# A change to a kernel

A Trainium2 kernel in Tile. Each change is traced through the code before it is run; then its result is given, and at the end why.

## The inputs

From the reference program:

~~~python
D_MODEL = 2048
BATCH = 1
SEQ = 256
DEPTH = 1
CTX_LEN = 256
GRID_W = 64
HEAD_DIM = D_MODEL // 16
N_HEADS_A = 8
N_KV_A = 2
GQA_GROUP = N_HEADS_A // N_KV_A
WINDOW = 128
BLOCK = 128
N_HEADS_B = 8
NB_ROWS = 8
NB_COLS = 16
D_FF = ((8 * D_MODEL // 3 + 255) // 256) * 256
CONV_W = 3
ROPE_BASE = 10000.0
EPS = 1e-6
NEG_INF = -1e30
W_QA = N_HEADS_A * HEAD_DIM
W_KA = N_KV_A * HEAD_DIM
W_B = N_HEADS_B * HEAD_DIM
SPLIT_WIDTHS = (W_QA, W_KA, W_KA, W_B, W_B, W_B, D_MODEL, D_MODEL)
SPLIT_POINTS = tuple(sum(SPLIT_WIDTHS[:i + 1]) for i in range(len(SPLIT_WIDTHS) - 1))
D_IN = sum(SPLIT_WIDTHS)
kernel_name = 'hybrid_dit_window_gqa_natten_convffn'
_drawn_inputs = setup_inputs
def setup_inputs(seed: int = 0) -> dict:
    key = jax.random.key(seed)
    ks = jax.random.split(key, 20)
    def nrm(k, shape, scale):
        return jax.random.normal(k, shape, jnp.float32) * scale
    def gain(k):
        return 1.0 + nrm(k, (DEPTH, D_MODEL), 0.05)
    return {
        'x': nrm(ks[0], (BATCH, SEQ, D_MODEL), 1.0),
        'c': nrm(ks[1], (BATCH, D_MODEL), 1.0),
        'ctx': nrm(ks[2], (BATCH, CTX_LEN, D_MODEL), 1.0),
        'c_ctx': nrm(ks[3], (D_MODEL,), 1.0),
        'w_mod': nrm(ks[4], (DEPTH, D_MODEL, 6 * D_MODEL), D_MODEL ** -0.5),
        'b_mod': nrm(ks[5], (DEPTH, 6 * D_MODEL), 0.01),
        'g_attn_pre': gain(ks[6]),
        'g_attn_post': gain(ks[7]),
        'g_ffn_pre': gain(ks[8]),
        'g_ffn_post': gain(ks[9]),
        'w_in': nrm(ks[10], (DEPTH, D_MODEL, D_IN), D_MODEL ** -0.5),
        'sink_a': nrm(ks[11], (DEPTH, N_HEADS_A), 1.0),
        'rpb_b': nrm(ks[12], (DEPTH, N_HEADS_B, 2 * NB_ROWS - 1, 2 * NB_COLS - 1), 0.5),
        'w_br_a': nrm(ks[13], (DEPTH, W_QA, D_MODEL), W_QA ** -0.5),
        'w_br_b': nrm(ks[14], (DEPTH, W_B, D_MODEL), W_B ** -0.5),
        'w_o': nrm(ks[15], (DEPTH, D_MODEL, D_MODEL), D_MODEL ** -0.5),
        'w_up': nrm(ks[16], (DEPTH, D_MODEL, 2 * D_FF), D_MODEL ** -0.5),
        'conv_w': nrm(ks[17], (DEPTH, CONV_W, 2 * D_FF), CONV_W ** -0.5),
        'conv_b': nrm(ks[18], (DEPTH, 2 * D_FF), 0.01),
        'w_down': nrm(ks[19], (DEPTH, D_FF, D_MODEL), D_FF ** -0.5),
    }
def setup_inputs(seed=0):
    import zlib
    import numpy as np
    out = dict(_drawn_inputs(seed))
    spreads = {}
    factors = {'b_mod': 2.933, 'sink_a': 8.0, 'conv_b': 8.0}
    for name, (base, spread) in spreads.items():
        noise = np.random.default_rng([zlib.crc32(name.encode()), seed]).standard_normal(out[name].shape)
        drawn = base * np.exp(spread * noise) if base else spread * noise
        out[name] = jnp.asarray(drawn.astype(out[name].dtype))
    for name, factor in factors.items():
        out[name] = (out[name] * factor).astype(out[name].dtype)
    return out
~~~

## The kernel

This version passes the check below. Parts that the changes do not touch are left out, as marked.

~~~python
from contextlib import ExitStack
import numpy as np
import concourse.bass as bass
import concourse.tile as tile
from concourse import mybir
from concourse._compat import with_exitstack
from concourse.masks import make_identity
F32 = mybir.dt.float32
F32R = mybir.dt.float32r
AF = mybir.ActivationFunctionType
ALU = mybir.AluOpType
P = 128
D = 2048
KT = D // P
S = 256
L = 256
T2 = S + L
HD = 128
NHA, NKVA, NHB = 8, 2, 8
GRP = NHA // NKVA
DFF = 5632
FT = DFF // P
NMOD = 96
EPS = 1e-6
NEG = -1e30
SCALE = HD ** -0.5
C_BMOD = 0
C_GPRE1 = 96
C_GPOST1 = 112
C_GPRE2 = 128
C_GPOST2 = 144
C_CW = 160
C_CB = C_CW + 3 * 2 * FT
C_SINK = C_CB + 2 * FT
NCOL = C_SINK + NHA
B_V = 0
B_Q = 10
B_BR = B_Q + 16
B_WO = B_BR + 48
B_UP = B_WO + 16
B_DN = B_UP + 88
NBLK = B_DN + 44
NK1 = 6
NK2 = NKVA + NHB - NK1
KW = (NKVA + NHB) * P
@with_exitstack
def layer_kernel(ctx, tc, xc, xt, ccol, crow, wm_sc, wm_sh, wm_b, cols, wk, ws, rope, mask_a, bias_b, out):
    nc = tc.nc
    sync = nc.sync
    cp = ctx.enter_context(tc.tile_pool(name="cp", bufs=1))
    wp = ctx.enter_context(tc.tile_pool(name="wp", bufs=2))
    up = ctx.enter_context(tc.tile_pool(name="up", bufs=2))
    ps = ctx.enter_context(tc.tile_pool(name="ps", bufs=1, space=bass.MemoryType.PSUM))
    def acc(name):
        return ps.tile([P, 512], F32, tag="a", bufs=6, name=name)
    def bank(name):
        return ps.tile([P, 512], F32, tag="b", bufs=2, name=name)
    col = cp.tile([P, NCOL], F32, name="col")
    cc = cp.tile([P, KT, 32], F32, name="cc")
    ident = cp.tile([P, P], F32, name="ident")
    ones = cp.tile([P, P], F32, name="ones")
    modx = cp.tile([P, 64], F32, name="modx")
    gcol = cp.tile([P, 2, KT], F32, name="gcol")
    bgc = cp.tile([P, KT], F32, name="bgc")
    eps = cp.tile([P, 1], F32, name="eps")
# ... lines 66 to 71 left out
    cr = cp.tile([KT, P], F32, name="cr")
# ... lines 73 to 77 left out
    nmod = [0]
    def raw_block(src, shape=(P, 2048)):
        nraw[0] += 1
        r = wp.tile([P, 2048], F32, tag="raw", bufs=4, name=f"raw{nraw[0]}")
        n = int(np.prod(shape[1:]))
        v = r[:, :n]
        sync.dma_start(out=v if len(shape) == 2 else v.rearrange("p (a b) -> p a b", a=shape[1]), in_=src)
        return v
    def split(hi, lo, src, after=None):
        with ExitStack() as es:
            if after:
                es.enter_context(tc.issue_after(after[0]))
            nc.scalar.activation(hi, src, AF.Copy)
        with ExitStack() as es:
            if after:
                es.enter_context(tc.issue_after(after[1]))
            nc.vector.tensor_tensor(out=lo, in0=src, in1=hi, op=ALU.subtract)
    def halves(r, pool=None, after=None):
        n = r.shape[-1]
        b = 1 if pool else 2
        h = (pool or wp).tile([P, 2048], F32R, tag="wh", bufs=b, name=f"wh{nraw[0]}")
        lo = (pool or wp).tile([P, 2048], F32R, tag="wl", bufs=b, name=f"wl{nraw[0]}")
        split(h[:, :n], lo[:, :n], r, after)
        return h, lo
# ... lines 102 to 104 left out
    raws, parts, nblk, place, queue = {}, {}, [0], {}, {}
    def load_to(i):
        for q in range(min(i, len(srcs) - 1) + 1):
            if q not in raws:
                raws[q] = raw_block(*srcs[q])
    def split_to(i):
        load_to(i)
        for q in range(min(i, len(srcs) - 1) + 1):
            if q not in parts:
                parts[q] = halves(raws[q], place.get(q), queue.get(q))
    def block(ahead=2):
        i = nblk[0]
        nblk[0] += 1
        split_to(i + 1)
        load_to(i + ahead)
        return parts[i]
    def mm2(pt, wh, wl, act, k0, n, kk0, first, last, step=P, off=0):
        for i in range(n):
            a = act[:, kk0 + i]
            w = slice((k0 + i) * step + off, (k0 + i) * step + off + P)
            nc.tensor.matmul(pt[:, :], wh[:, w], a, start=first and i == 0, stop=False, skip_group_check=True)
            nc.tensor.matmul(pt[:, :S], wl[:, w], a[:, 0], start=False, stop=last and i == n - 1, skip_group_check=True)
    def add_halves(out_, pt, nm):
        t = up.tile([P, S], F32, tag="half", bufs=2, name=f"half_{nm}")
        nc.scalar.activation(t[:], pt[:, S:], AF.Copy)
        nc.vector.tensor_tensor(out=out_, in0=pt[:, :S], in1=t[:], op=ALU.add)
    def rstd_of(pt, dst):
        nc.scalar.activation(dst, pt, AF.Sqrt, scale=1.0 / D, bias=eps[:, 0:1])
        nc.vector.reciprocal(dst, dst)
    held, mod_end = [], [48]
    def load_mod():
        if nmod[0] + len(held) < mod_end[0]:
            held.append(raw_block(wm_b[nmod[0] + len(held)]))
    def mods(n, row, ahead=1):
        for _ in range(min(n, mod_end[0] - nmod[0])):
            if not held:
                load_mod()
            r = held.pop(0)
            j = nmod[0]
            nmod[0] += 1
            if ahead:
                load_mod()
            nc.vector.scalar_tensor_tensor(
                out=r, in0=r, scalar=1.0, in1=row, op0=ALU.mult, op1=ALU.mult, accum_out=modx[:, j : j + 1])
    def silu_row(pool):
        r = pool.tile([P, D], F32, tag="crb", bufs=1, name=f"crb{nmod[0]}")
        sync.dma_start(out=r, in_=sild.rearrange("a b -> (a b)").partition_broadcast(P))
        return r
    def warm_sqrt(src, nm):
        t = up.tile([P, 1], F32, tag="warm", bufs=1, name=f"warm_{nm}")
        nc.scalar.activation(t[:], src, AF.Sqrt)
    def gain_row(i, j0, g0, dst):
        g = up.tile([P, KT], F32, tag="half", bufs=2, name=f"gr{i}")
        nc.vector.tensor_tensor(
            out=g[:], in0=modx[:, j0 : j0 + KT], in1=col[:, C_BMOD + 32 + j0 : C_BMOD + 32 + j0 + KT], op=ALU.add)
        nc.vector.tensor_tensor(out=g[:], in0=g[:], in1=col[:, g0 : g0 + KT], op=ALU.mult)
        pt = bank(f"ptg{i}")
        nc.tensor.transpose(pt[:KT, :P], g[:], ident[:])
        e = up.tile([P, P], F32, tag="half", bufs=2, name=f"ge{i}")
        nc.scalar.activation(e[:KT, :], pt[:KT, :P], AF.Copy)
        sync.dma_start(out=ggd[i], in_=e[:KT, :])
        sync.dma_start(out=dst, in_=ggd[i].rearrange("a b -> (a b)").partition_broadcast(P))
    zs = ExitStack()
    with ExitStack() as mx:
        hp = mx.enter_context(tc.tile_pool(name="hp", bufs=1))
        hx = hp.tile([P, KT, 2, S], F32R, name="hx")
        with ExitStack() as at:
            ap = at.enter_context(tc.tile_pool(name="ap", bufs=1, side="right"))
            kT = ap.tile([P, NKVA + NHB, T2], F32, name="kT")
            def rope_of(t, which, nm):
                tr = vp.tile([P, S], F32, tag="tr", name=f"tr_{nm}")
                for a, b in ((0, 64), (64, 0)):
                    nc.scalar.activation(tr[a : a + 64, :], t[b : b + 64, :], AF.Copy)
                nc.vector.tensor_tensor(out=t, in0=t, in1=rp[:, 2 * which], op=ALU.mult)
                nc.vector.tensor_tensor(out=tr[:], in0=tr[:], in1=rp[:, 2 * which + 1], op=ALU.mult)
                nc.vector.tensor_tensor(out=t, in0=t, in1=tr[:], op=ALU.add)
            kv = at.enter_context(ExitStack())
            hcp = kv.enter_context(tc.tile_pool(name="hcp", bufs=1))
            hc = hcp.tile([P, KT, 2, L], F32R, name="hc")
            shc = hcp.tile([P, KT, 32], F32, name="shc")
            hh = (hx, hc)
            st = kv.enter_context(ExitStack())
            sp = st.enter_context(tc.tile_pool(name="sp", bufs=1, side="right"))
            xn = sp.tile([P, KT, T2], F32, name="xn")
            ssq = sp.tile([P, T2], F32, name="ssq")
            rs = sp.tile([P, T2], F32, name="rs")
            Gc = sp.tile([P, KT, 2], F32, name="Gc")
# ... lines 192 to 196 left out
            rsc = {}
            def load_sc(k):
                if k < KT:
                    rsc[k] = raw_block(wm_sc[k])
            def scale_of(k):
                r = rsc[k]
                pm = bank(f"pm{k}")
                for q in range(KT):
                    j = q % 4
                    nc.tensor.matmul(
                        pm[32 * j : 32 * j + 32, :P], cc[:, q, :], r[:, q * P : q * P + P], start=q < 4, stop=q >= KT - 4)
                ev = sp.tile([P, P], F32, tag="ev", bufs=2, name=f"ev{k}")
                nc.scalar.activation(ev[:], pm[:, :P], AF.Copy)
                pt = bank(f"ptm{k}")
                nc.tensor.transpose(pt[:, :P], ev[:], ident[:])
                red = sp.tile([P, 2], F32, tag="red", bufs=2, name=f"red{k}")
                nc.vector.tensor_reduce(
                    out=red[:], in_=pt[:, :P].rearrange("p (j w) -> p w j", j=4)[:, 0:2, :],
                    axis=mybir.AxisListType.X, op=ALU.add)
                nc.vector.tensor_scalar(
                    out=Gc[:, k, :], in0=red[:], scalar1=col[:, C_GPRE1 + k : C_GPRE1 + k + 1],
                    scalar2=bgc[:, k : k + 1], op0=ALU.mult, op1=ALU.add)
                hf = sp.tile([P, T2], F32, tag="hf", bufs=2, name=f"hg{k}")
                for v in range(2):
                    nc.vector.tensor_scalar(
                        out=hf[:, v * S : v * S + S], in0=xn[:, k, v * S : v * S + S], scalar1=Gc[:, k, v : v + 1],
                        scalar2=None, op0=ALU.mult)
                for v in range(2):
                    split(hh[v][:, k, 0], hh[v][:, k, 1], hf[:, v * S : v * S + S])
                sq = sp.tile([P, T2], F32, tag="sq", bufs=2, name=f"sq{k}")
                nc.scalar.activation(sq[:], xn[:, k], AF.Square)
                nc.gpsimd.tensor_tensor(out=ssq[:], in0=ssq[:], in1=sq[:], op=ALU.add)
            def keys(pk, wh, wl, o, k):
                w = slice(o, o + P)
                for a, wt in ((0, wh), (1, wh), (0, wl)):
                    for v in range(2):
                        nc.tensor.matmul(
                            pk[:, v * S : v * S + S], wt[:, w], hh[v][:, k, a],
                            start=k == 0 and a == 0 and wt is wh and v == 0, stop=k == KT - 1 and wt is wl,
                            skip_group_check=True)
            load_sc(0)
            sync.dma_start(out=cr, in_=crow)
            nc.scalar.activation(cr[:], cr[:], AF.Silu)
            sync.dma_start(out=xn[:, 0:2], in_=xc[:, 0:2])
            load_to(0)
            load_sc(1)
            scale_of(0)
            pk = [acc(f"pk{i}") for i in range(NK1)]
            for k in range(KT):
                if k % 2 == 0 and k + 2 < KT:
                    sync.dma_start(out=xn[:, k + 2 : k + 4], in_=xc[:, k + 2 : k + 4])
                load_sc(k + 2)
                if k % 2 == 0:
                    wh, wl = block(1)
                if k + 1 < KT:
                    scale_of(k + 1)
                else:
                    pss = bank("pss")
                    nc.tensor.matmul(pss[:], ones[:], ssq[:], start=True, stop=True)
                    rstd_of(pss[:], rs[:])
                for i in range(NK1):
                    keys(pk[i], wh, wl, (k % 2) * NK1 * P + i * P, k)
            for i in range(NK1):
                nc.vector.tensor_tensor(out=kT[:, i], in0=pk[i][:], in1=rs[:], op=ALU.mult)
            sync.dma_start(out=sild, in_=cr)
            pm = bank("pmsh")
            pk = [acc(f"pk{NK1 + i}") for i in range(NK2)]
            rsh = {k: raw_block(wm_sh[k]) for k in range(2)}
            for g in range(4):
                wh, wl = block(1)
                for k in range(4 * g, 4 * g + 4):
                    if k + 2 < KT:
                        rsh[k + 2] = raw_block(wm_sh[k + 2])
                    for j in range(4):
                        nc.tensor.matmul(
                            pm[32 * j : 32 * j + 32, :], cc[:, k, :], rsh[k][:, 512 * j : 512 * j + 512],
                            start=k == 0, stop=k == KT - 1)
                    nc.vector.tensor_tensor(out=xn[:, k], in0=xn[:, k], in1=rs[:], op=ALU.mult)
                    for i in range(NK2):
                        keys(pk[i], wh, wl, (k % 4) * NK2 * P + i * P, k)
            ev = sp.tile([P, 512], F32, tag="hf", bufs=2, name="evsh")
            nc.scalar.activation(ev[:], pm[:], AF.Copy)
            pt = bank("ptsh")
            for b in range(4):
                nc.tensor.transpose(pt[:, b * P : b * P + P], ev[:, b * P : b * P + P], ident[:])
            view = pt[:].rearrange("p (b j w) -> p j b w", b=4, j=4, w=32)
            bm = col[:, C_BMOD : C_BMOD + KT].rearrange("p (j b) -> p j b", j=4)
            for v in range(2):
                nc.vector.tensor_tensor(
                    out=shc[:].rearrange("p (j b) w -> p j b w", j=4)[:, :, :, v],
                    in0=view[:, :, :, v], in1=bm, op=ALU.add)
            for k in range(KT):
                if k in (0, 3):
                    for i in (0, 1) if k == 0 else (2, 3):
                        nc.vector.tensor_tensor(out=kT[:, NK1 + i], in0=pk[i][:], in1=rs[:], op=ALU.mult)
                hf = sp.tile([P, T2], F32, tag="hf", bufs=2, name=f"hf{k}")
                for v in range(2):
                    h_ = hf[:, v * S : v * S + S]
                    nc.vector.tensor_scalar(
                        out=h_, in0=xn[:, k, v * S : v * S + S], scalar1=Gc[:, k, v : v + 1],
                        scalar2=shc[:, k, v : v + 1], op0=ALU.mult, op1=ALU.add)
                    split(hh[v][:, k, 0], hh[v][:, k, 1], h_)
            st.close()
            vp = at.enter_context(tc.tile_pool(name="vp", bufs=1, side="right"))
            vv = vp.tile([P, 4, 1280], F32, name="vv")
            cbp = kv.enter_context(tc.tile_pool(name="cbp", bufs=1))
            rp = vp.tile([P, 4, S], F32, name="rp")
            sync.dma_start(out=rp, in_=rope)
            bz = vp.tile([P, 7, S], F32, name="bz")
            crb = silu_row(cbp)
            sync.dma_start(out=bz[:, 0:2], in_=mask_a)
            nc.gpsimd.memset(bz[:, 6], 0.0)
            pc = bank("pc")
            nkc = [0]
            def key_shift(n):
                for _ in range(n):
                    k = nkc[0]
                    nkc[0] += 1
                    r = raw_block(wk[k], (P, KW))
                    for j in range(4):
                        n_ = min(384, KW - 384 * j)
                        nc.tensor.matmul(
                            pc[32 * j : 32 * j + 32, :n_], shc[:, k, :], r[:, 384 * j : 384 * j + n_],
                            start=k == 0, stop=k == KT - 1)
            nb = 0
            for c, (n0, nw, per) in enumerate(((0, 512, 4), (512, 512, 4), (1024, 256, 8))):
                pv = [acc(f"pv{c}_{i}") for i in range(4)]
                for g in range(KT // per):
# ... lines 325 to 339 left out
                    if nb == 9:
                        ev = cbp.tile([P, 384], F32, tag="evk", name="evk")
# ... lines 342 to 345 left out
                        for b in range(3):
                            nc.tensor.transpose(pt[:, b * P : b * P + P], ev[:, b * P : b * P + P], ident[:])
                        kb = cbp.tile([P, 384], F32, tag="kb", name="kb")
                        nc.vector.tensor_copy(kb[:], pt[:, :384])
                        for i in range(NKVA + NHB):
                            for v in range(2):
                                o_ = (i % 3) * P + 32 * (i // 3) + v
                                nc.scalar.activation(
                                    kT[:, i, v * S : v * S + S], kT[:, i, v * S : v * S + S], AF.Identity, bias=kb[:, o_ : o_ + 1])
                for i in range(4):
                    nc.scalar.activation(vv[:, i, n0 : n0 + nw], pv[i][:, :nw], AF.Copy)
            kv.close()
            gq = mx.enter_context(tc.tile_pool(name="gq", bufs=2))
            sgs = {}
            op = mx.enter_context(tc.tile_pool(name="op", bufs=1))
            ob = op.tile([P, 2 * NHA, S], F32, name="ob")
            at2 = at.enter_context(tc.tile_pool(name="at2", bufs=2, side="right"))
            def gate_done(j, i):
                def f(pg):
                    g = gq.tile([P, S], F32, tag=f"g{i}", name=f"g{j}_{i}")
                    add_halves(g[:], pg, f"g{j}_{i}")
                    sgs[j, i] = g
                return f
            qs, ra = {}, {}
            def q_split(hd, t):
                qs[hd] = at2.tile([P, 2, S], F32R, tag="q", bufs=3, name=f"q{hd}")
                split(qs[hd][:, 0], qs[hd][:, 1], t)
            def q_rope(hd):
                if hd < NHA:
                    t = ra.pop(hd)
                    rope_of(t[:], 0, f"q{hd}")
                    q_split(hd, t[:])
            def q_done(hd):
                def f(pq):
                    qt_ = at2.tile([P, S], F32, tag="rq", bufs=1, name=f"rq{hd}")
                    if hd < NHA:
                        ra[hd] = qt_
                        add_halves(qt_[:], pq, f"q{hd}")
                    else:
                        t = up.tile([P, S], F32, tag="half", name=f"qb{hd}")
                        nc.scalar.activation(t[:], pq[:, S:], AF.Copy, scale=SCALE)
                        nc.vector.scalar_tensor_tensor(
                            out=qt_[:], in0=pq[:, :S], scalar=SCALE, in1=t[:], op0=ALU.mult, op1=ALU.add)
                        q_split(hd, qt_[:])
# ... lines 390 to 392 left out
            def fill(half):
                if half == 0:
                    n = len(todo)
                    if not n:
                        return
                    cur[:] = [block(2), acc(f"pq{n}"), todo.pop(0)]
                if cur:
                    (wh, wl), pq, done = cur
                    mm2(pq, wh, wl, hx, 8 * half, 8, 8 * half, half == 0, half == 1)
                    if half == 1:
                        done(pq)
                        cur.clear()
            pTs, sms, ks, vs = {}, {}, {}, {}
            def keys_of(hd):
                i = NHB + hd // GRP if hd < NHA else hd - NHA
                if i not in ks:
                    ks[i] = [at2.tile([P, T2], F32R, tag=f"k{q}", bufs=1, name=f"k{q}_{i}") for q in range(2)]
                    split(ks[i][0][:], ks[i][1][:], kT[:, i])
                return ks[i]
            def vals_of(hd):
                i = hd // GRP if hd < NHA else 2 + hd - NHA
                if i not in vs:
                    vs[i] = [at2.tile([P, 4, P], F32R, tag=f"v{q}", bufs=1, name=f"v{q}_{i}") for q in range(2)]
                    split(vs[i][0][:], vs[i][1][:], vv[:, :, i * P : i * P + P])
                return vs[i]
            def scores(hd):
# ... lines 419 to 423 left out
                st_ = at2.tile([P, 2, 4], F32, tag="st", bufs=3, name=f"st{hd}")
                for qt in range(2):
# ... lines 426 to 429 left out
                    sm = sms[hd, qt] = at2.tile([P, T2], F32, tag="sm", bufs=4, name=f"sm{hd}_{qt}")
# ... lines 431 to 442 left out
            def transposes(hd):
                pT = pTs[hd] = at2.tile([P, 4, 2, S], F32R, tag="pT", bufs=1, name=f"pT{hd}")
                for qt in range(2):
                    pt = bank(f"pt{hd}_{qt}")
                    for b in range(4):
                        nc.tensor.transpose(pt[:, b * P : b * P + P], sms[hd, qt][:, b * P : b * P + P], ident[:])
                    cs = slice(qt * P, qt * P + P)
                    split(pT[:, :, 0, cs], pT[:, :, 1, cs], pt[:].rearrange("p (b q) -> p b q", b=4))
            def values(hd):
                vh, vl = vals_of(hd)
                po = acc(f"po{hd}")
                for b in range(4):
                    for q, (v_, a) in enumerate(((vh, 0), (vh, 1), (vl, 0))):
                        nc.tensor.matmul(
                            po[:, :S], v_[:, b], pTs[hd][:, b, a], start=b == 0 and q == 0, stop=b == 3 and q == 2)
                nc.scalar.activation(ob[:, hd], po[:, :S], AF.Copy)
            NH = NHA + NHB
# ... lines 460 to 482 left out
        zp = zs.enter_context(tc.tile_pool(name="zp", bufs=1, side="right"))
        zz = zp.tile([P, KT, 2, S], F32R, name="zz")
        br = zs.enter_context(ExitStack())
        gp = br.enter_context(tc.tile_pool(name="gp", bufs=2, side="right"))
        crb = silu_row(gp)
        oab = gp.tile([P, 2 * NHA, 2, S], F32R, bufs=1, name="oab")
        def gate(j, i):
            wh, wl = block()
            pg = acc(f"pg{j}_{i}")
            mm2(pg, wh, wl, hx, 0, KT, 0, True, True)
            mods(1 if nmod[0] < 40 else 0, crb[:], nmod[0] < 39)
            gate_done(j, i)(pg)
            nc.scalar.activation(sgs[j, i][:], sgs[j, i][:], AF.Sigmoid)
        for j in range(KT):
            if j == 0:
                for g in ((0, 0), (0, 1), (1, 0)):
                    nc.scalar.activation(sgs[g][:], sgs[g][:], AF.Sigmoid)
                gate(1, 1)
                for hd in range(2 * NHA):
                    split(oab[:, hd, 0], oab[:, hd, 1], ob[:, hd])
            elif j + 1 < KT:
                gate(j + 1, 0)
                gate(j + 1, 1)
            sg = [sgs[j, 0], sgs[j, 1]]
            wh, wl = block()
            for i in range(2):
                pb = acc(f"pb{j}_{i}")
                mm2(pb, wh, wl, oab, i * 8, 8, i * 8, True, True)
                t = gp.tile([P, S], F32, tag="bt", name=f"bt{j}_{i}")
                add_halves(t[:], pb, f"b{j}_{i}")
                nc.vector.tensor_tensor(out=sg[i][:], in0=sg[i][:], in1=t[:], op=ALU.mult)
            nc.vector.tensor_tensor(out=sg[0][:], in0=sg[0][:], in1=sg[1][:], op=ALU.add)
            split(zz[:, j, 0], zz[:, j, 1], sg[0][:])
        br.close()
    def norm_gain(act, nk, yg, grow, ss, nm, lead, done, extra=lambda c: None):
        for c in range(4):
            py = [acc(f"py_{nm}{c}_{t}") for t in range(2)]
            cs = slice(c * 512, c * 512 + 512)
            def part(wts, g, t):
                wh, wl = wts
                for kk in range(4):
                    k = 4 * g + kk
                    w = slice(kk * 512, kk * 512 + 512)
                    for q, (a, wt) in enumerate(((0, wh), (1, wh), (0, wl))):
                        nc.tensor.matmul(
                            py[t][:], act[:, k, a, t * P : t * P + P], wt[:, w],
                            start=k == 0 and q == 0, stop=k == nk - 1 and q == 2)
            def close(t):
                nc.scalar.activation(yg[:, t, cs], py[t][:], AF.Square, accum_out=ss[:, t, c : c + 1])
                nc.vector.tensor_tensor(out=yg[:, t, cs], in0=py[t][:], in1=grow[:, cs], op=ALU.mult)
            n = nk // 4
            for g in range(n if c < 3 else n - lead):
                wts = block(3)
                for t in range(2):
                    part(wts, g, t)
                extra(c)
            if c < 3:
                for t in range(2):
                    close(t)
                if c == 1:
                    warm_sqrt(ss[:, 0, 0:1], nm)
            else:
                wts = []
                for g in range(n - lead, n):
                    wts.append(block(3))
                    part(wts[-1], g, 0)
                for t in range(2):
                    if t:
                        for i, g in enumerate(range(n - lead, n)):
                            part(wts[i], g, 1)
                    close(t)
                    done(t)
    def rstd_tok(ss, r):
        nc.vector.tensor_reduce(out=r, in_=ss, axis=mybir.AxisListType.X, op=ALU.add)
        rstd_of(r, r)
    hs = ctx.enter_context(ExitStack())
    h2p = hs.enter_context(tc.tile_pool(name="h2p", bufs=1))
    h2 = h2p.tile([P, KT, 2, S], F32R, name="h2")
    with ExitStack() as ys:
        yp = ys.enter_context(tc.tile_pool(name="yp", bufs=1))
        x1 = yp.tile([P, 2, D], F32, name="x1")
        sync.dma_start(out=x1, in_=xt)
        yg = yp.tile([P, 2, D], F32, name="yg")
        grow = yp.tile([P, D], F32, name="grow")
        ss = yp.tile([P, 2, 2, 4], F32, name="ss")
        r = yp.tile([P, 2, 2], F32, name="r")
        crb = silu_row(yp)
        gain_row(0, 0, C_GPOST1, grow)
        place[12 + B_UP - 1] = yp
        def residual(t):
            rstd_tok(ss[:, 0, t], r[:, 0, t : t + 1])
            for c in range(4):
                cs = slice(c * 512, c * 512 + 512)
                nc.vector.scalar_tensor_tensor(
                    out=x1[:, t, cs], in0=yg[:, t, cs], scalar=r[:, 0, t : t + 1], in1=x1[:, t, cs],
                    op0=ALU.mult, op1=ALU.add)
                nc.scalar.activation(yg[:, t, cs], x1[:, t, cs], AF.Square, accum_out=ss[:, 1, t, c : c + 1])
            rstd_tok(ss[:, 1, t], r[:, 1, t : t + 1])
            for c in range(4):
                cs = slice(c * 512, c * 512 + 512)
                if c % 2:
                    a_ = nc.scalar.activation(yg[:, t, cs], x1[:, t, cs], AF.Copy, scale=r[:, 1, t : t + 1])
                else:
                    v_ = nc.vector.tensor_scalar(
                        out=yg[:, t, cs], in0=x1[:, t, cs], scalar1=r[:, 1, t : t + 1], scalar2=None, op0=ALU.mult)
            sync.dma_start(out=x1d[:, t], in_=x1[:, t])
            if t:
                queue[12 + B_UP + 1] = (a_.ins, v_.ins)
        def last_mods(c):
            if nmod[0] == 48:
                return
            mods(1, crb[:])
            if nmod[0] == 48:
                nc.vector.tensor_tensor(
                    out=modx[:, 16:48], in0=modx[:, 16:48], in1=col[:, C_BMOD + 48 : C_BMOD + 80], op=ALU.add)
                nc.vector.scalar_tensor_tensor(
                    out=gcol[:, 1, :], in0=modx[:, 32:48], scalar=1.0, in1=col[:, C_GPRE2 : C_GPRE2 + KT],
                    op0=ALU.add, op1=ALU.mult)
        norm_gain(zz, KT, yg, grow, ss[:, 0], "o", 3, residual, last_mods)
        zs.close()
        for b in range(8):
            pt = bank(f"ptx{b}")
            for f in range(2):
                for t in range(2):
                    o_ = (2 * b + f) * P
                    nc.tensor.transpose(pt[:, f * S + t * P : f * S + t * P + P], yg[:, t, o_ : o_ + P], ident[:])
            for f in range(2):
                j = 2 * b + f
                g_, s_ = gcol[:, 1, j : j + 1], modx[:, 16 + j : 17 + j]
                nc.scalar.activation(h2[:, j, 0], pt[:, f * S : f * S + S], AF.Identity, scale=g_, bias=s_)
                t_ = up.tile([P, S], F32, tag="half", bufs=2, name=f"h2t{j}")
                nc.vector.tensor_scalar(
                    out=t_[:], in0=pt[:, f * S : f * S + S], scalar1=g_, scalar2=s_, op0=ALU.mult, op1=ALU.add)
                nc.vector.tensor_tensor(out=h2[:, j, 1], in0=t_[:], in1=h2[:, j, 0], op=ALU.subtract)
    fp = ctx.enter_context(tc.tile_pool(name="fp", bufs=1, side="right"))
    cv = hs.enter_context(tc.tile_pool(name="cv", bufs=2))
    crb = silu_row(cv)
    mod_end[0] = 64
    ff = fp.tile([P, FT, 2, S], F32R, name="ff")
    def conv(pu, f, i):
        u = cv.tile([P, S], F32, tag="u", name=f"u{f}")
        add_halves(u[:], pu, f"u{f}")
        a = cv.tile([P, S], F32, tag=f"a{i}", name=f"a{f}")
        cw = [col[:, C_CW + 3 * f + q : C_CW + 3 * f + q + 1] for q in range(3)]
        nc.scalar.activation(a[:], u[:], AF.Identity, scale=cw[1], bias=col[:, C_CB + f : C_CB + f + 1])
        nc.vector.scalar_tensor_tensor(
            out=a[:, 1:], in0=u[:, : S - 1], scalar=cw[0], in1=a[:, 1:], op0=ALU.mult, op1=ALU.add)
        nc.vector.scalar_tensor_tensor(
            out=a[:, : S - 1], in0=u[:, 1:], scalar=cw[2], in1=a[:, : S - 1], op0=ALU.mult, op1=ALU.add)
        return a
    def gate(j, a, g):
        nc.scalar.activation(g[:], g[:], AF.Silu)
        nc.vector.tensor_tensor(out=a[:], in0=a[:], in1=g[:], op=ALU.mult)
        split(ff[:, j, 0], ff[:, j, 1], a[:])
    pu = [acc(f"pu0_{i}") for i in range(4)]
    for g in range(4):
        wh, wl = block(3)
        for kk in range(4):
            k = 4 * g + kk
            for i in range(4):
                mm2(pu[i], wh, wl, h2, kk, 1, k, k == 0, k == KT - 1, step=512, off=i * P)
    for j in range(2):
        a, g = (conv(pu[2 * j + i], j + i * FT, i) for i in range(2))
        gate(j, a, g)
    for j in range(2, FT):
        uu = []
        for i in range(2):
            wh, wl = block(3)
            pu = acc(f"pu{j}_{i}")
            mm2(pu, wh, wl, h2, 0, KT, 0, True, True)
            mods(i if j % 2 == 0 and j > 3 else 0, crb[:])
            uu.append(conv(pu, j + i * FT, i))
        gate(j, *uu)
    hs.close()
    yp = ctx.enter_context(tc.tile_pool(name="yp2", bufs=1))
    x1 = yp.tile([P, 2, D], F32, name="x1b")
    sync.dma_start(out=x1, in_=x1d)
    yg = yp.tile([P, 2, D], F32, name="yg2")
    grow = yp.tile([P, D], F32, name="grow2")
    ss = yp.tile([P, 2, 4], F32, name="ss_2")
    r = yp.tile([P, 2], F32, name="r_2")
    gain_row(1, 48, C_GPOST2, grow)
    def finish(t):
        rstd_tok(ss[:, t], r[:, t : t + 1])
        for c in range(4):
            cs = slice(c * 512, c * 512 + 512)
            nc.vector.scalar_tensor_tensor(
                out=x1[:, t, cs], in0=yg[:, t, cs], scalar=r[:, t : t + 1], in1=x1[:, t, cs],
                op0=ALU.mult, op1=ALU.add)
            (sync if c % 2 else nc.scalar).dma_start(out=out[:, t, cs], in_=x1[:, t, cs])
    norm_gain(ff, FT, yg, grow, ss, "d", 2, finish)
def _constants():
    half = HD // 2
# ... lines 676 to 696 left out
_INS = ["xc", "xt", "ccol", "crow", "wm_sc", "wm_sh", "wm_b", "cols", "wk", "ws", "rope", "mask_a", "bias_b"]
def _layout(x, c, ctx, c_ctx, w_mod, b_mod, g_attn_pre, g_attn_post, g_ffn_pre, g_ffn_post,
# ... lines 699 to 702 left out
    def feat(a):
        return a.T.reshape(KT, P, -1).transpose(1, 0, 2)
    def cols_of(v):
        return v.reshape(-1, P).T
    def units(w):
        k, n = w.shape
        return w.reshape(k // P, P, n // P, P).transpose(2, 1, 0, 3)
# ... lines 710 to 723 left out
    ws = np.empty((NBLK, P, 2048), w_in.dtype)
    qa, ka, va, qb, kb, vb, ga, gb = np.split(w_in, np.cumsum([1024, 256, 256, 1024, 1024, 1024, 2048])[:7], axis=1)
    qa, ka = (a.reshape(D, -1, HD)[:, :, perm].reshape(D, -1) for a in (qa, ka))
    flat = lambda a: a.reshape(-1, P, 2048)
    o["wk"] = np.concatenate([kb, ka], axis=1).reshape(KT, P, KW)
    def slabs(w, n):
        k = 2048 // n
        return w.reshape(-1, k, P, w.shape[1] // n, n).transpose(3, 0, 2, 1, 4).reshape(-1, P, 2048)
    v = np.concatenate([va, vb], axis=1)
    ws[B_V : B_V + 8] = slabs(v[:, :1024], 512)
    ws[B_V + 8 : B_Q] = slabs(v[:, 1024:], 256)
    ws[B_Q : B_Q + 8] = flat(units(qa))
    ws[B_Q + 8 : B_BR] = flat(units(qb))
    gates = np.stack([flat(units(ga)), flat(units(gb))], axis=1)
    branch = np.concatenate(
        [units(f(w_br_a)[0]).reshape(KT, P, 1024), units(f(w_br_b)[0]).reshape(KT, P, 1024)], axis=2)
    ws[B_BR : B_BR + 2] = gates[0]
    br = ws[B_BR + 2 : B_WO - 1].reshape(KT - 1, 3, P, 2048)
    br[:, :2] = gates[1:]
    br[:, 2] = branch[:-1]
    ws[B_WO - 1] = branch[-1]
    ws[B_WO:B_UP] = slabs(f(w_o)[0], 512)
    wu = f(w_up)[0]
    first = np.concatenate([wu[:, i * P + q * DFF : i * P + q * DFF + P] for i in range(2) for q in range(2)], axis=1)
    ws[B_UP : B_UP + 4] = slabs(first, 512)
    u = flat(units(wu))
    ws[B_UP + 4 : B_DN : 2] = u[2:FT]
    ws[B_UP + 5 : B_DN : 2] = u[FT + 2 :]
    ws[B_DN:] = slabs(f(w_down)[0], 512)
    o["ws"] = ws
    o["rope"], o["mask_a"] = rope, mask
    bias = np.where(ok[None], f(rpb_b)[0][:, dr, dc], np.float32(NEG)).astype(np.float32)
    o["bias_b"] = bias.reshape(NHB, 2, P, S).transpose(0, 2, 1, 3)
    return {k: np.ascontiguousarray(o[k]) for k in _INS}
def kernel(**inputs):
# ... lines 759 to 765 left out
    for name in _INS:
        a = laid[name]
        arrays[f"in_{name}_dram"] = a
        args.append(nc.dram_tensor(f"in_{name}_dram", a.shape, _mybir.dt.from_np(a.dtype), kind="ExternalInput").ap())
    args.append(nc.dram_tensor("out_0_dram", (P, 2, D), _mybir.dt.from_np(np.dtype("float32")), kind="ExternalOutput").ap())
# ... lines 771 to 776 left out
~~~

## The check

Each version is built for the chip and then run in the instruction-level simulator with its race detector on. The run must end, and the outputs must be finite and agree with the reference within bounds. A version can fail by a data race, a semaphore race, a deadlock, NaN or inf, wrong values, a read of memory that it has not written, or a refusal by the build. The simulator fills memory that was never written with NaN and refuses most reads of bytes that still belong to an earlier tile. Tile gives a tile its slot at its first write; tiles of one tag take their slots in the order in which the code first writes them, while other ready work may be reordered; a deadlock over slots is found when the kernel is built.

## Change 1, to the kernel above

~~~diff
--- before.py
+++ after.py
@@ -164,6 +164,10 @@
         nc.scalar.activation(e[:KT, :], pt[:KT, :P], AF.Copy)
         sync.dma_start(out=ggd[i], in_=e[:KT, :])
         sync.dma_start(out=dst, in_=ggd[i].rearrange("a b -> (a b)").partition_broadcast(P))
+    def keep_busy(n, nm):
+        pt = bank(f"busy_{nm}")
+        for _ in range(n):
+            nc.tensor.matmul(pt[:, :P], ones[:], ident[:], start=True, stop=True)
     zs = ExitStack()
     with ExitStack() as mx:
         hp = mx.enter_context(tc.tile_pool(name="hp", bufs=1))
@@ -216,13 +220,11 @@
                 nc.vector.tensor_scalar(
                     out=Gc[:, k, :], in0=red[:], scalar1=col[:, C_GPRE1 + k : C_GPRE1 + k + 1],
                     scalar2=bgc[:, k : k + 1], op0=ALU.mult, op1=ALU.add)
-                hf = sp.tile([P, T2], F32, tag="hf", bufs=2, name=f"hg{k}")
                 for v in range(2):
-                    nc.vector.tensor_scalar(
-                        out=hf[:, v * S : v * S + S], in0=xn[:, k, v * S : v * S + S], scalar1=Gc[:, k, v : v + 1],
-                        scalar2=None, op0=ALU.mult)
-                for v in range(2):
-                    split(hh[v][:, k, 0], hh[v][:, k, 1], hf[:, v * S : v * S + S])
+                    h_, x_, g_ = hh[v][:, k], xn[:, k, v * S : v * S + S], Gc[:, k, v : v + 1]
+                    nc.scalar.activation(h_[:, 0], x_, AF.Copy, scale=g_)
+                    nc.vector.scalar_tensor_tensor(
+                        out=h_[:, 1], in0=x_, scalar=g_, in1=h_[:, 0], op0=ALU.mult, op1=ALU.subtract)
                 sq = sp.tile([P, T2], F32, tag="sq", bufs=2, name=f"sq{k}")
                 nc.scalar.activation(sq[:], xn[:, k], AF.Square)
                 nc.gpsimd.tensor_tensor(out=ssq[:], in0=ssq[:], in1=sq[:], op=ALU.add)
@@ -235,12 +237,15 @@
                             start=k == 0 and a == 0 and wt is wh and v == 0, stop=k == KT - 1 and wt is wl,
                             skip_group_check=True)
             load_sc(0)
+            sync.dma_start(out=xn[:, 0:1], in_=xc[:, 0:1])
+            load_to(0)
+            load_sc(1)
             sync.dma_start(out=cr, in_=crow)
             nc.scalar.activation(cr[:], cr[:], AF.Silu)
-            sync.dma_start(out=xn[:, 0:2], in_=xc[:, 0:2])
-            load_to(0)
-            load_sc(1)
+            sync.dma_start(out=xn[:, 1:2], in_=xc[:, 1:2])
+            keep_busy(13, "0")
             scale_of(0)
+            keep_busy(8, "1")
             pk = [acc(f"pk{i}") for i in range(NK1)]
             for k in range(KT):
                 if k % 2 == 0 and k + 2 < KT:
@@ -271,7 +276,11 @@
                         nc.tensor.matmul(
                             pm[32 * j : 32 * j + 32, :], cc[:, k, :], rsh[k][:, 512 * j : 512 * j + 512],
                             start=k == 0, stop=k == KT - 1)
-                    nc.vector.tensor_tensor(out=xn[:, k], in0=xn[:, k], in1=rs[:], op=ALU.mult)
+                    for v in range(2):
+                        x_ = xn[:, k, v * S : v * S + S]
+                        nc.vector.scalar_tensor_tensor(
+                            out=x_, in0=x_, scalar=Gc[:, k, v : v + 1], in1=rs[:, v * S : v * S + S],
+                            op0=ALU.mult, op1=ALU.mult)
                     for i in range(NK2):
                         keys(pk[i], wh, wl, (k % 4) * NK2 * P + i * P, k)
             ev = sp.tile([P, 512], F32, tag="hf", bufs=2, name="evsh")
@@ -289,13 +298,11 @@
                 if k in (0, 3):
                     for i in (0, 1) if k == 0 else (2, 3):
                         nc.vector.tensor_tensor(out=kT[:, NK1 + i], in0=pk[i][:], in1=rs[:], op=ALU.mult)
-                hf = sp.tile([P, T2], F32, tag="hf", bufs=2, name=f"hf{k}")
                 for v in range(2):
-                    h_ = hf[:, v * S : v * S + S]
-                    nc.vector.tensor_scalar(
-                        out=h_, in0=xn[:, k, v * S : v * S + S], scalar1=Gc[:, k, v : v + 1],
-                        scalar2=shc[:, k, v : v + 1], op0=ALU.mult, op1=ALU.add)
-                    split(hh[v][:, k, 0], hh[v][:, k, 1], h_)
+                    h_, x_, s_ = hh[v][:, k], xn[:, k, v * S : v * S + S], shc[:, k, v : v + 1]
+                    nc.scalar.activation(h_[:, 0], x_, AF.Identity, bias=s_)
+                    nc.vector.scalar_tensor_tensor(
+                        out=h_[:, 1], in0=x_, scalar=s_, in1=h_[:, 0], op0=ALU.add, op1=ALU.subtract)
             st.close()
             vp = at.enter_context(tc.tile_pool(name="vp", bufs=1, side="right"))
             vv = vp.tile([P, 4, 1280], F32, name="vv")
@@ -356,13 +363,13 @@
                     nc.scalar.activation(vv[:, i, n0 : n0 + nw], pv[i][:, :nw], AF.Copy)
             kv.close()
             gq = mx.enter_context(tc.tile_pool(name="gq", bufs=2))
-            sgs = {}
+            sgs, gpool = {}, [gq]
             op = mx.enter_context(tc.tile_pool(name="op", bufs=1))
             ob = op.tile([P, 2 * NHA, S], F32, name="ob")
             at2 = at.enter_context(tc.tile_pool(name="at2", bufs=2, side="right"))
             def gate_done(j, i):
                 def f(pg):
-                    g = gq.tile([P, S], F32, tag=f"g{i}", name=f"g{j}_{i}")
+                    g = gpool[j > 1].tile([P, S], F32, tag=f"g{i}", bufs=3 if j > 1 else 2, name=f"g{j}_{i}")
                     add_halves(g[:], pg, f"g{j}_{i}")
                     sgs[j, i] = g
                 return f
@@ -484,13 +491,14 @@
         zz = zp.tile([P, KT, 2, S], F32R, name="zz")
         br = zs.enter_context(ExitStack())
         gp = br.enter_context(tc.tile_pool(name="gp", bufs=2, side="right"))
+        gpool.append(gp)
         crb = silu_row(gp)
         oab = gp.tile([P, 2 * NHA, 2, S], F32R, bufs=1, name="oab")
         def gate(j, i):
             wh, wl = block()
             pg = acc(f"pg{j}_{i}")
             mm2(pg, wh, wl, hx, 0, KT, 0, True, True)
-            mods(1 if nmod[0] < 40 else 0, crb[:], nmod[0] < 39)
+            mods(1, crb[:])
             gate_done(j, i)(pg)
             nc.scalar.activation(sgs[j, i][:], sgs[j, i][:], AF.Sigmoid)
         for j in range(KT):
@@ -498,13 +506,16 @@
                 for g in ((0, 0), (0, 1), (1, 0)):
                     nc.scalar.activation(sgs[g][:], sgs[g][:], AF.Sigmoid)
                 gate(1, 1)
+                gate(2, 0)
+                gate(2, 1)
                 for hd in range(2 * NHA):
                     split(oab[:, hd, 0], oab[:, hd, 1], ob[:, hd])
-            elif j + 1 < KT:
-                gate(j + 1, 0)
-                gate(j + 1, 1)
+            elif j + 2 < KT:
+                gate(j + 2, 0)
+                gate(j + 2, 1)
             sg = [sgs[j, 0], sgs[j, 1]]
             wh, wl = block()
+            mods(1 if j else 0, crb[:])
             for i in range(2):
                 pb = acc(f"pb{j}_{i}")
                 mm2(pb, wh, wl, oab, i * 8, 8, i * 8, True, True)
@@ -514,7 +525,7 @@
             nc.vector.tensor_tensor(out=sg[0][:], in0=sg[0][:], in1=sg[1][:], op=ALU.add)
             split(zz[:, j, 0], zz[:, j, 1], sg[0][:])
         br.close()
-    def norm_gain(act, nk, yg, grow, ss, nm, lead, done, extra=lambda c: None):
+    def norm_gain(act, nk, yg, grow, ss, nm, lead, done, extra=None):
         for c in range(4):
             py = [acc(f"py_{nm}{c}_{t}") for t in range(2)]
             cs = slice(c * 512, c * 512 + 512)
@@ -535,7 +546,8 @@
                 wts = block(3)
                 for t in range(2):
                     part(wts, g, t)
-                extra(c)
+                if extra:
+                    extra(c, g)
             if c < 3:
                 for t in range(2):
                     close(t)
@@ -561,47 +573,45 @@
     with ExitStack() as ys:
         yp = ys.enter_context(tc.tile_pool(name="yp", bufs=1))
         x1 = yp.tile([P, 2, D], F32, name="x1")
-        sync.dma_start(out=x1, in_=xt)
+        def load_x(c, g):
+            if g == 0 and c in (1, 2):
+                sync.dma_start(out=x1[:, c - 1], in_=xt[:, c - 1])
         yg = yp.tile([P, 2, D], F32, name="yg")
         grow = yp.tile([P, D], F32, name="grow")
         ss = yp.tile([P, 2, 2, 4], F32, name="ss")
         r = yp.tile([P, 2, 2], F32, name="r")
-        crb = silu_row(yp)
+        nc.vector.tensor_tensor(
+            out=modx[:, 16:48], in0=modx[:, 16:48], in1=col[:, C_BMOD + 48 : C_BMOD + 80], op=ALU.add)
+        nc.vector.scalar_tensor_tensor(
+            out=gcol[:, 1, :], in0=modx[:, 32:48], scalar=1.0, in1=col[:, C_GPRE2 : C_GPRE2 + KT],
+            op0=ALU.add, op1=ALU.mult)
         gain_row(0, 0, C_GPOST1, grow)
         place[12 + B_UP - 1] = yp
         def residual(t):
             rstd_tok(ss[:, 0, t], r[:, 0, t : t + 1])
             for c in range(4):
                 cs = slice(c * 512, c * 512 + 512)
-                nc.vector.scalar_tensor_tensor(
+                v_ = nc.vector.scalar_tensor_tensor(
                     out=x1[:, t, cs], in0=yg[:, t, cs], scalar=r[:, 0, t : t + 1], in1=x1[:, t, cs],
                     op0=ALU.mult, op1=ALU.add)
-                nc.scalar.activation(yg[:, t, cs], x1[:, t, cs], AF.Square, accum_out=ss[:, 1, t, c : c + 1])
+                a_ = nc.scalar.activation(yg[:, t, cs], x1[:, t, cs], AF.Square, accum_out=ss[:, 1, t, c : c + 1])
+            if t == 0:
+                queue[12 + B_UP] = (a_.ins, v_.ins)
             rstd_tok(ss[:, 1, t], r[:, 1, t : t + 1])
             for c in range(4):
                 cs = slice(c * 512, c * 512 + 512)
                 if c % 2:
-                    a_ = nc.scalar.activation(yg[:, t, cs], x1[:, t, cs], AF.Copy, scale=r[:, 1, t : t + 1])
+                    nc.scalar.activation(yg[:, t, cs], x1[:, t, cs], AF.Copy, scale=r[:, 1, t : t + 1])
                 else:
-                    v_ = nc.vector.tensor_scalar(
+                    nc.vector.tensor_scalar(
                         out=yg[:, t, cs], in0=x1[:, t, cs], scalar1=r[:, 1, t : t + 1], scalar2=None, op0=ALU.mult)
             sync.dma_start(out=x1d[:, t], in_=x1[:, t])
-            if t:
-                queue[12 + B_UP + 1] = (a_.ins, v_.ins)
-        def last_mods(c):
-            if nmod[0] == 48:
-                return
-            mods(1, crb[:])
-            if nmod[0] == 48:
-                nc.vector.tensor_tensor(
-                    out=modx[:, 16:48], in0=modx[:, 16:48], in1=col[:, C_BMOD + 48 : C_BMOD + 80], op=ALU.add)
-                nc.vector.scalar_tensor_tensor(
-                    out=gcol[:, 1, :], in0=modx[:, 32:48], scalar=1.0, in1=col[:, C_GPRE2 : C_GPRE2 + KT],
-                    op0=ALU.add, op1=ALU.mult)
-        norm_gain(zz, KT, yg, grow, ss[:, 0], "o", 3, residual, last_mods)
+        norm_gain(zz, KT, yg, grow, ss[:, 0], "o", 3, residual, load_x)
         zs.close()
+        pu = [acc(f"pu0_{i}") for i in range(4)]
+        keep_busy(20, "2")
         for b in range(8):
-            pt = bank(f"ptx{b}")
+            pt = (acc if b % 2 else bank)(f"ptx{b}")
             for f in range(2):
                 for t in range(2):
                     o_ = (2 * b + f) * P
@@ -609,11 +619,13 @@
             for f in range(2):
                 j = 2 * b + f
                 g_, s_ = gcol[:, 1, j : j + 1], modx[:, 16 + j : 17 + j]
-                nc.scalar.activation(h2[:, j, 0], pt[:, f * S : f * S + S], AF.Identity, scale=g_, bias=s_)
+                a_ = nc.scalar.activation(h2[:, j, 0], pt[:, f * S : f * S + S], AF.Identity, scale=g_, bias=s_)
                 t_ = up.tile([P, S], F32, tag="half", bufs=2, name=f"h2t{j}")
                 nc.vector.tensor_scalar(
                     out=t_[:], in0=pt[:, f * S : f * S + S], scalar1=g_, scalar2=s_, op0=ALU.mult, op1=ALU.add)
-                nc.vector.tensor_tensor(out=h2[:, j, 1], in0=t_[:], in1=h2[:, j, 0], op=ALU.subtract)
+                v_ = nc.vector.tensor_tensor(out=h2[:, j, 1], in0=t_[:], in1=h2[:, j, 0], op=ALU.subtract)
+                if j == 3:
+                    queue[12 + B_UP + 1] = (a_.ins, v_.ins)
     fp = ctx.enter_context(tc.tile_pool(name="fp", bufs=1, side="right"))
     cv = hs.enter_context(tc.tile_pool(name="cv", bufs=2))
     crb = silu_row(cv)
@@ -634,25 +646,31 @@
         nc.scalar.activation(g[:], g[:], AF.Silu)
         nc.vector.tensor_tensor(out=a[:], in0=a[:], in1=g[:], op=ALU.mult)
         split(ff[:, j, 0], ff[:, j, 1], a[:])
-    pu = [acc(f"pu0_{i}") for i in range(4)]
     for g in range(4):
         wh, wl = block(3)
         for kk in range(4):
             k = 4 * g + kk
             for i in range(4):
                 mm2(pu[i], wh, wl, h2, kk, 1, k, k == 0, k == KT - 1, step=512, off=i * P)
-    for j in range(2):
-        a, g = (conv(pu[2 * j + i], j + i * FT, i) for i in range(2))
-        gate(j, a, g)
+    done = [lambda: gate(0, *(conv(pu[i], i * FT, i) for i in range(2))),
+            lambda: gate(1, *(conv(pu[2 + i], 1 + i * FT, i) for i in range(2)))]
+    def pair(j):
+        uu = []
+        def first(p):
+            uu.append(conv(p, j, 0))
+        def second(p):
+            gate(j, uu[0], conv(p, j + FT, 1))
+        return first, second
     for j in range(2, FT):
-        uu = []
-        for i in range(2):
+        for i, f in enumerate(pair(j)):
             wh, wl = block(3)
-            pu = acc(f"pu{j}_{i}")
-            mm2(pu, wh, wl, h2, 0, KT, 0, True, True)
             mods(i if j % 2 == 0 and j > 3 else 0, crb[:])
-            uu.append(conv(pu, j + i * FT, i))
-        gate(j, *uu)
+            while done:
+                done.pop(0)()
+            p = acc(f"pu{j}_{i}")
+            mm2(p, wh, wl, h2, 0, KT, 0, True, True)
+            done.append(lambda f=f, p=p: f(p))
+    done.pop()()
     hs.close()
     yp = ctx.enter_context(tc.tile_pool(name="yp2", bufs=1))
     x1 = yp.tile([P, 2, D], F32, name="x1b")
@@ -737,11 +755,12 @@
     gates = np.stack([flat(units(ga)), flat(units(gb))], axis=1)
     branch = np.concatenate(
         [units(f(w_br_a)[0]).reshape(KT, P, 1024), units(f(w_br_b)[0]).reshape(KT, P, 1024)], axis=2)
-    ws[B_BR : B_BR + 2] = gates[0]
-    br = ws[B_BR + 2 : B_WO - 1].reshape(KT - 1, 3, P, 2048)
-    br[:, :2] = gates[1:]
-    br[:, 2] = branch[:-1]
-    ws[B_WO - 1] = branch[-1]
+    ws[B_BR : B_BR + 4] = gates[:2].reshape(4, P, 2048)
+    ws[B_BR + 4 : B_BR + 6] = gates[2]
+    br = ws[B_BR + 6 : B_WO - 3].reshape(KT - 3, 3, P, 2048)
+    br[:, 0] = branch[:-3]
+    br[:, 1:] = gates[3:]
+    ws[B_WO - 3 : B_WO] = branch[-3:]
     ws[B_WO:B_UP] = slabs(f(w_o)[0], 512)
     wu = f(w_up)[0]
     first = np.concatenate([wu[:, i * P + q * DFF : i * P + q * DFF + P] for i in range(2) for q in range(2)], axis=1)
~~~

### Trace

1. Hunks in order.
 - `keep_busy`: new bank tiles (tag "b", 2 slots), n matmuls of `ones` by `ident` into columns 0–127.
 - `scale_of`: `hg` removed; `hh[v][:, k]` is written directly by ScalarE and VectorE.
 - Start: `xn` columns 0 and 1 load separately, the `cr` load moves later, and two `keep_busy` calls are added.
 - Second key loop: `xn` is multiplied in place by `Gc` and `rs`.
 - Shift loop: `hf{k}` removed, shift added directly.
 - Gates: `gpool` list, tags g0/g1 with 3 slots in `gp`, gates run two ahead, `mods` also after branch blocks.
 - `norm_gain`: `extra(c, g)`; `load_x` loads `x1`; the `modx`/`gcol` finish moves ahead of the projection.
 - `queue` keys and instructions change; `pu` is made earlier; odd `ptx` tiles come from tag "a".
 - FFN: `done` closures delay `conv`/`gate` by one block.
 - `ws`: branch area relaid.

2. `keep_busy`. Both operands are [P,128] F32 in SBUF, and the output is 128 fp32 columns of one bank, legal for TensorE. Who writes `ones` and `ident` is in left-out lines; `scale_of(0)` already reads `ident` here, and the tiles are made at the top. Tag b is first written busy_0, pm0, ptm0, busy_1, pm1. Nothing reads a busy tile, so its slot is released after its last matmul, with no dependence on later work. Is an accumulation disturbed? Each call has its own bank, and `start=True` clears only that bank.

3. Start order. `scale_of(0)` reads `xn[:, 0]`, loaded by `xn[:, 0:1]`; `scale_of(1)` reads `xn[:, 1]`, loaded by `xn[:, 1:2]`. At k=0 the loop loads columns 2:4, at k=14 nothing. Raw order stays sc0, block 0, sc1. `cr` is stored to `sild` only after the first key loop, so its Silu still comes first.

4. Direct split. `nc.scalar.activation(h_[:, 0], x_, AF.Copy, scale=g_)` gives hi = g·x rounded to F32R; the VectorE op gives g·x − hi into F32R. A [P,1] scale on Copy is an ordinary per-partition pointer operand. The two tensor inputs start at partition 0, so the quadrant hazard between two SBUF inputs does not arise. Values match the old hf, hi, hf−hi.

5. Is `Gc` applied twice or lost? Old: (xn·rs)·Gc + shc. New: `xn` becomes xn·Gc·rs in the second loop, k=0..15, and the shift loop adds `shc` only. `Gc[:, k]` was written for every k by the end of the first loop, and `ssq` had taken squares of raw `xn` by then too. The second loop's `keys` read `hh`, not `xn`, and `kT` is still multiplied by `rs`. The arithmetic agrees. The in-place writes and the overwriting of `hh` after `keys` are tile accesses that the framework orders. Tag "hf" now has the single tile `evsh`.

6. Gate slots. (0,0),(0,1),(1,0),(1,1) use `gpool[False]` = `gq`: two per tag, two slots. `gpool[1]` is appended before `gate(2, 0)`. Under g0 in `gp`: j=0 writes 2, j=1 writes 3, j=2 writes 4 while 2 and 3 live: three slots. At j=3, gate 5 needs gate 2's slot, whose last reader is the `split` ending j=2, emitted earlier. At j=13 gate 15 is written. No cycle. Sigmoid reaches every gate: three in the j==0 loop, the rest in `gate`.

7. Weight order against consumption. Fill takes gates (0,0),(0,1),(1,0); j=0 takes (1,1),(2,0),(2,1), branch 0: the first six blocks are `gates[:2]`, `gates[2]`. j=1 takes gates 3, branch 1. After branch j in the layout come gates j+3, for j=0..12; 48−6−3 = 39 = 13·3 fills the reshape. j=13 takes gate 15's pair, then branch 13; j=14 and 15 take the last two. This matches `branch[-3:]`.

8. Does `modx` reach 48 before `modx[:, 16:48]` is finalised? The count N0 on entry to this stage is set in left-out lines. The passing version made 29 gate calls, then `last_mods` 4+4+4+1 = 13 times, and wrote `gcol` only on reaching 48; hence N0+29+13 ≥ 48, N0 ≥ 6. The new version makes 3+26 = 29 gate calls plus 15 branch calls: 6+44 = 50, capped by `mod_end[0] - nmod[0]`. So 48 is reached. `load_mod` stops at 48, leaving `held` empty, and `crb` in `gp` is not needed afterwards. FFN calls at j=4,6,..,42 number 20 for 16 columns.

9. Space in bytes for the gate stage, which grows by 6 KiB. cp: 2080+2048+512+512+256+128+64+32+512 = 6144. wp 65536. up 2048+32. hx 32768. gq 4096. ob 16384. zz 32768. gp: 8192+32768+2048+6144 = 49152. Total 208928, or 204.0 KiB, against about 208 KiB usable per partition by the Trainium skill's SBUF page: some 4064 bytes spare. Any tile in the left-out lines is not counted. The key stage has the old tags, and the `yp` stage loses 8192 bytes of `crb`.

10. Raw slots, four. After `block()` in a gate, block i+2 is unsplit and i+1 is splitting; `mods` has one held and one loading. The new load can wait for split i+1, whose wh slot waits for block i−1's matmuls, all earlier. No cycle. In the FFN, `block(3)` plus `mods` holds i+2, i+3, r and the new one, again freed by earlier work.

11. `x1`. `load_x` loads token half 0 at (c=1, g=0) and half 1 at (2, 0); both g ranges are full there, and `residual` runs at c=3. The second `norm_gain` passes no `extra`, and `if extra` skips it.

12. Queue edges. Block 12+B_UP−1 splits 12+B_UP before `residual(0)` sets `queue[12 + B_UP]`, so that entry is unused: an ordering hint lost, not a dependence. `queue[12 + B_UP + 1]` is set at j=3, before the first FFN `block(3)` uses it, and points at instructions that do not need that split.

13. PSUM tag a near the FFN. First writes: py pair, ptx1, 3, 5, 7, then pu0_0..3, since the `pu` tiles get slots only at their matmuls. The `py` slots free by `close`, the `ptx` slots by evacuation into `h2`, and neither waits on `pu`. Six suffice.

14. Closures. At (2,0) both initial lambdas run before `p` is written, reading `pu[0..3]`; `pu` is no longer rebound. Afterwards `f=f, p=p` bind early. `first` of j runs at (j,1), `second` at (j+1,0); the last, (43,1), is left for `done.pop()()`, ahead of `hs.close()`. Every ff column 0..43 is written. a0, a1 and u have two slots, one pair in progress.

15. Weighing: no fault found. The riskiest new access is the early read of `modx[:, 16:48]`, closed by `mods(1 if j else 0, crb[:])` with the count of step 8; the space margin in step 9 is the residual doubt. The forecast is a pass.

Verdict before the run: it passes the check (chance of passing: 86 in 100).

### Result

The version passed the check.

## Why change 1 passed

A near version deadlocked:

~~~text
DeadlockException: Deadlock detected!
Tile g4_0_5071 (needed by I-5074, InstTensorTensor from kernel.py::130) is waiting for a slot of tag 'g0' of pool 'gp' (bufs=2); all of that tag's slots are held by g2_0_4742, g3_0_4921.
Tile half_b2_0_5150 (needed by I-5151, InstActivation from kernel.py::129) is waiting for a slot of tag 'half' of pool 'up' (bufs=2); all of that tag's slots are held by half_g4_0_5072, half_g4_1_5119.
Tile g4_1_5118 (needed by I-5121, InstTensorTensor from kernel.py::130) is waiting for a slot of tag 'g1' of pool 'gp' (bufs=2); all of that tag's slots are held by g2_1_4789, g3_1_4968.
[cut]
~~~

From that version to this one:

~~~diff
--- before.py
+++ after.py
@@ -370,5 +370,5 @@
             def gate_done(j, i):
                 def f(pg):
-                    g = gpool[j > 1].tile([P, S], F32, tag=f"g{i}", name=f"g{j}_{i}")
+                    g = gpool[j > 1].tile([P, S], F32, tag=f"g{i}", bufs=3 if j > 1 else 2, name=f"g{j}_{i}")
                     add_halves(g[:], pg, f"g{j}_{i}")
                     sgs[j, i] = g
~~~

The likeliest place to break is the gate stage, which now runs two gates ahead. At j=2 the code calls `gate(4, 0)` and `gate(4, 1)` before it multiplies `sg[0]` and `sg[1]` of gate 2. Gates 2, 3 and 4 are then alive together under each of the tags g0 and g1.

The line that keeps this right is `bufs=3 if j > 1 else 2`. Without it the tile takes the pool's own count, `bufs=2`, from `gp`.

The near version's message shows the cycle. `g4_0_5071` waits while `g2_0_4742` and `g3_0_4921` hold both slots of g0. The add of I-5074 therefore cannot write, and `half_g4_0_5072`, which it reads, stays held; `half_g4_1_5119` is held likewise through g1. `half_b2_0_5150` then finds no slot of tag half. It belongs to the branch sum whose result multiplies gate 2, so gate 2 is never released.

With three slots, gate 4 writes at once. Gate 5, at j=3, takes gate 2's slot, whose last readers are emitted at the end of j=2, before gate 5's own half tiles. The rule comes from the code and the message: a tag needs as many slots as tiles are alive before the first release, if that release waits on work held up behind the newest tile, as here through tag half. Gates 0 and 1 stay in `gq`, two per tag. The build found the near deadlock, so that version never became a program.

The trace in hindsight. The forecast was right. Step 6 decided it: it counts gates 2, 3 and 4 alive at j=2 and matches them to three slots, which the near version's message confirms. It did not follow the half tiles that close the cycle in that message.



Step 15 named the early read of `modx[:, 16:48]` as the riskiest access, where the gate slots were the place that broke in the near version.

Step 2 rested on left-out lines for who writes `ones` and `ident`, step 7 for the first three gates in `todo`, step 8 for the starting count, which it bounded from the passing version, and step 9 for any tile not printed. The pass settles the doubt about space and shows values within the bounds; it says nothing of timing on a chip.

To carry over. When a loop is made to run a producer one step further ahead, count the tiles of each tag alive at the moment the new one is first written, and check that the slot count covers them before the oldest one's last reader is emitted.
